# A change to a kernel

A Trainium2 kernel in Tile. Each change is traced through the code before it is run; then its result is given, and at the end why.

## The inputs

From the reference program:

~~~python
D_MODEL = 1024
BATCH = 1
SEQ = 512
DEPTH = 2
HEAD_DIM = 64
FOX_HEADS = 8
NSA_HEADS = 8
NSA_KV_HEADS = 2
NSA_GROUP = NSA_HEADS // NSA_KV_HEADS
CMP_BLOCK = 32
CMP_STRIDE = 16
CMP_HIDDEN = 4 * HEAD_DIM
SEL_BLOCK = 64
SEL_TOPK = 16
WINDOW = 512
Q_BLOCK = 128
ROPE_THETA = 500000.0
ROPE_DIM = HEAD_DIM // 4
D_FF = 4 * D_MODEL
RMS_EPS = 1e-6
FORGET_BIAS_INIT = 3.0
FORCE_SCORE = 1e6
NEG_BIG = -1e30
FOX_W = FOX_HEADS * HEAD_DIM
NSA_W = NSA_HEADS * HEAD_DIM
KV_W = NSA_KV_HEADS * HEAD_DIM
SPLITS = (FOX_W, FOX_W, FOX_W, FOX_HEADS, NSA_W, 6 * KV_W, 3 * NSA_HEADS, D_MODEL, D_MODEL)
D_IN = sum(SPLITS)
kernel_name = 'hybrid_fox_nsa_block'
_drawn_inputs = setup_inputs
def setup_inputs(seed: int = 0) -> dict:
    key = jax.random.key(seed)
    ks = jax.random.split(key, 17)
    f32 = jnp.float32
    nrm = lambda k, shape, fan_in: jax.random.normal(k, shape, f32) * fan_in ** -0.5
    return {
        'x': jax.random.normal(ks[0], (BATCH, SEQ, D_MODEL), f32),
        'norm_mix': 1.0 + 0.02 * jax.random.normal(ks[1], (DEPTH, D_MODEL), f32),
        'w_in': nrm(ks[2], (DEPTH, D_MODEL, D_IN), D_MODEL),
        'b_forget': FORGET_BIAS_INIT + 0.1 * jax.random.normal(ks[3], (DEPTH, FOX_HEADS), f32),
        'cmp_pos': 0.02 * jax.random.normal(ks[4], (DEPTH, 2, CMP_BLOCK, HEAD_DIM), f32),
        'cmp_w1': nrm(ks[5], (DEPTH, 2, CMP_BLOCK * HEAD_DIM, CMP_HIDDEN), CMP_BLOCK * HEAD_DIM),
        'cmp_b1': 0.02 * jax.random.normal(ks[6], (DEPTH, 2, CMP_HIDDEN), f32),
        'cmp_w2': nrm(ks[7], (DEPTH, 2, CMP_HIDDEN, HEAD_DIM), CMP_HIDDEN),
        'cmp_b2': 0.02 * jax.random.normal(ks[8], (DEPTH, 2, HEAD_DIM), f32),
        'w_o_fox': nrm(ks[9], (DEPTH, FOX_W, D_MODEL), FOX_W),
        'w_o_nsa': nrm(ks[10], (DEPTH, NSA_W, D_MODEL), NSA_W),
        'w_out': nrm(ks[11], (DEPTH, D_MODEL, D_MODEL), D_MODEL),
        'norm_mlp': 1.0 + 0.02 * jax.random.normal(ks[12], (DEPTH, D_MODEL), f32),
        'w_up': nrm(ks[13], (DEPTH, D_MODEL, D_FF), D_MODEL),
        'w_down': 0.5 * nrm(ks[14], (DEPTH, D_FF, D_MODEL), D_FF),
        'norm_final': 1.0 + 0.02 * jax.random.normal(ks[15], (D_MODEL,), f32),
    }
def setup_inputs(seed=0):
    import zlib
    import numpy as np
    out = dict(_drawn_inputs(seed))
    spreads = {}
    factors = {'norm_mix': 6.233,
     'b_forget': 3.511,
     'cmp_pos': 8.0,
     'cmp_b1': 8.0,
     'cmp_b2': 7.141,
     'norm_mlp': 3.565,
     'norm_final': 2.855}
    for name, (base, spread) in spreads.items():
        noise = np.random.default_rng([zlib.crc32(name.encode()), seed]).standard_normal(out[name].shape)
        drawn = base * np.exp(spread * noise) if base else spread * noise
        out[name] = __import__('jax').numpy.asarray(drawn.astype(out[name].dtype))
    for name, factor in factors.items():
        out[name] = (out[name] * factor).astype(out[name].dtype)
    return out
~~~

## The kernel

This version passes the check below. Parts that the changes do not touch are left out, as marked.

~~~python
from collections import deque
from contextlib import ExitStack
import numpy as np
import concourse.bacc as bacc
import concourse.bass as bass
import concourse.tile as tile
from concourse import mybir
from concourse.bass_utils import run_bass_kernel_spmd
F32 = mybir.dt.float32
F32R = mybir.dt.float32r
AF = mybir.ActivationFunctionType
OP = mybir.AluOpType
AX = mybir.AxisListType
L = 2
D = 1024
T = 512
KT = D // 128
NB = T // 128
HD = 64
NEG = -1e30
BIG = 3.0e38
SWAP = [8, 9, 10, 11, 12, 13, 14, 15, 0, 1, 2, 3, 4, 5, 6, 7] + list(range(16, 32))
C_QA, C_KA, C_VA, C_F, C_QB = 0, 512, 1024, 1536, 1544
C_KC, C_VC, C_KS, C_VS, C_KW, C_VW = (2056 + 128 * i for i in range(6))
C_G, C_GA, C_GB = 2824, 2848, 3872
COLS = dict(b1=4, b2k=1, pos_k=16, pos_v=16, w2k=256, w2v=128, bf=8, b2v=64)
OFF, N_SMALL = {}, 0
# ... lines 28 to 30 left out
CONST = dict(ident=128, tri=128, mask=512, cmask=128, rowv=4, ccmp=64, scmp=64)
COFF, N_CONST = {}, 0
# ... lines 33 to 35 left out
def rope_tables(pos):
    inv = np.float32(500000.0) ** (-np.arange(8, dtype=np.float32) / np.float32(8))
    ang = pos.astype(np.float32)[:, None] * inv.astype(np.float32)[None, :]
    cos, sin = np.cos(ang).astype(np.float32), np.sin(ang).astype(np.float32)
    c = np.ones((HD, len(pos)), np.float32)
    s = np.zeros((HD, len(pos)), np.float32)
    c[:8], c[8:16] = cos.T, cos.T
    s[:8], s[8:16] = -sin.T, sin.T
    return np.concatenate([c, c]), np.concatenate([s, s])
def constants():
# ... lines 46 to 51 left out
    t["mask"] = m
    q = np.arange(NB)[None, :] * 128 + p[:, None]
    end = np.arange(32) * 16 + 31
    ok = (end[None, None, :] <= q[:, :, None]) & (np.arange(32) < 31)[None, None, :]
# ... lines 56 to 61 left out
def col_blocks(w):
    k, m = w.shape
    return np.ascontiguousarray(w.reshape(k // 128, 128, m // 128, 128).transpose(2, 1, 0, 3))
def row_chunks(w):
    return np.ascontiguousarray(w.reshape(4, 2, 128, w.shape[1]).transpose(0, 2, 1, 3))
def layout(a):
# ... lines 68 to 70 left out
    for l in range(L):
# ... lines 72 to 89 left out
        wup.append(col_blocks(a["w_up"][l]))
        wdn.append(col_blocks(a["w_down"][l][3072:])[:, :, [0, 2, 4, 6, 1, 3, 5, 7]])
        b = a["w_down"][l][:3072].reshape(6, 4, 128, 4, 2, 128)
        wd2.append(b.transpose(0, 3, 2, 4, 1, 5).reshape(6, 4, 128, 1024))
        w1.append(a["cmp_w1"][l].reshape(2, 8, 2, 128, 256).transpose(0, 1, 3, 2, 4))
        s = {}
        s["b1"] = a["cmp_b1"][l].reshape(2, 2, 128).transpose(2, 1, 0).reshape(128, 4)
        s["b2k"] = np.tile(a["cmp_b2"][l, 0], 2)[:, None]
        for n, i in (("pos_k", 0), ("pos_v", 1)):
            s[n] = a["cmp_pos"][l, i].reshape(16, 2, 64).transpose(1, 2, 0).reshape(128, 16)
        k2 = a["cmp_w2"][l, 0].reshape(2, 128, 64).transpose(1, 0, 2)
        s["w2k"] = np.concatenate([k2, k2], axis=2).reshape(128, 256)
        s["w2v"] = a["cmp_w2"][l, 1].reshape(2, 128, 64).transpose(1, 0, 2).reshape(128, 128)
        s["bf"] = np.broadcast_to(a["b_forget"][l], (128, 8))
        s["b2v"] = np.broadcast_to(a["cmp_b2"][l, 1], (128, 64))
        small.append(np.concatenate([s[n] for n in COLS], axis=1))
    st = lambda v: np.ascontiguousarray(np.stack(v), dtype=np.float32)
    d["wb"], d["wva"], d["wg2"], d["wo"] = st(wb), st(wva), st(wg2), st(wo)
    d["wout"], d["wup"], d["wdn"], d["wd2"], d["w1"], d["small"] = (
        st(v) for v in (wout, wup, wdn, wd2, w1, small))
    c = constants()
    d["const"] = np.ascontiguousarray(np.concatenate([c[n] for n in CONST], axis=1), dtype=np.float32)
    gains = [a["norm_mix"][0], a["norm_mlp"][0], a["norm_mix"][1], a["norm_mlp"][1], a["norm_final"]]
    d["gain"] = np.ascontiguousarray(np.stack(gains).reshape(5 * 8, 128).T, dtype=np.float32)
    cq, sq = rope_tables(np.arange(T))
    d["rope"] = np.ascontiguousarray(np.stack([cq, sq], axis=1))
    return d
def run(*gens):
    for g in gens:
        for _ in g:
            pass
class Body:
    def __init__(self, ctx, tc, nc, a):
        self.tc, self.nc, self.a = tc, nc, a
        P = lambda name, bufs, **kw: ctx.enter_context(tc.tile_pool(name=name, bufs=bufs, **kw))
        self.cp = P("cp", 1)
        self.sb = P("sb", 1)
        self.ps = P("ps", 2, space=bass.MemoryType.PSUM)
        self.dp = P("dp", 1, space=bass.MemoryType.DRAM)
    BUFS = dict(raw=2, wh=2, wl=2, u2=8, o2=8, va=4, t2=12, kd=2, kk=1, zz=4, pt=10, long=2, q2=3, vn=1, e=2, cp=2, a4=1, tmp=3,
                hl=2, r=1, crs=1, zc=4, tt=1, tf=1, small=1, cc=1, s4=6, big=1, g4=2)
    TINY = dict(s4=(4, 12), sm=(4, 8), g4=(4, 2), s16=(16, 2), s32=(32, 5), z=(32, 1), th=(96, 1), gates=(96, 1))
    def t(self, tag, shape, dt=F32, name=None):
        if tag in self.TINY:
            n, bufs = self.TINY[tag]
            o = self.offset[tag] + self.turns[tag] % bufs * n
            self.turns[tag] += 1
            v = self.tiny[:, o:o + int(np.prod(shape[1:]))]
            return v.rearrange("p (a b c) -> p a b c", a=shape[1], b=shape[2]) if len(shape) == 4 else \
                v.rearrange("p (a b) -> p a b", a=shape[1]) if len(shape) == 3 else v
        n = int(np.prod(shape[1:]))
        if tag in ("tmp", "small") and n < T:
            v = self.sb.tile([128, T], dt, name=name or tag, tag=tag, bufs=self.BUFS[tag])[:, :n]
            if len(shape) > 2:
                v = v.rearrange("p (a b) -> p a b", a=shape[1])
            if len(shape) > 3:
                raise ValueError(shape)
            return v
        bufs = self.BUFS[tag]
        if tag in self.LOCAL:
            tag += self.part
        return self.sb.tile(shape, dt, name=name or tag, tag=tag, bufs=bufs)
    LOCAL = "kd", "kk", "q2", "vn", "hl", "zz", "pt", "t2", "zc", "tt"
    part = "a0"
    def p(self, tag):
        if tag == "O":
            self.bank_o ^= 1
            if self.bank_o == self.held:
                self.bank_o ^= 1
            return self.O[:, self.bank_o]
        return self.ps.tile([128, 512], F32, name="ps_" + tag, tag=tag, bufs=2)
    bank_o, held = 0, None
    def fetch(self):
        if self.plan and self.plan[0] is not None:
            src, n, *tag = self.plan.popleft()
            tag = tag[0] if tag else self.raws.popleft() if self.raws else "raw"
            raw = self.t(tag, [128, 1024], name="raw")
            self.nc.sync.dma_start(raw[:, :n], src)
            self.loaded.append((raw, src, n))
    def convert(self):
        nc = self.nc
        if not self.loaded:
            self.fetch()
        if not self.loaded:
            return
        raw, src, n = self.loaded.popleft()
        if self.spots:
            h, lo = self.spots.popleft()
        else:
            h = self.t("wh", [128, 1024], F32R)
            lo = self.t("wl", [128, 1024], F32R)
        nc.scalar.copy(h[:, :n], raw[:, :n])
        nc.vector.tensor_tensor(lo[:, :n], raw[:, :n], h[:, :n].bitcast(F32), op=OP.subtract)
        self.split.append((h, lo, src, n))
        self.fetch()
    def weights(self, src, n=1024):
        if not self.split:
            self.convert()
        h, lo, s, m = self.split.popleft()
        assert str(s) == str(src) and m == n, (s, src, n)
        return h, lo
    def ahead(self):
        if not self.split:
            self.convert()
    spots = ()
    raws = deque()
    def gemm(self, ps, w, k0, xs, ks=8, start=True, stop=True):
        h, lo = w
        mm = self.nc.tensor.matmul
        for i in range(ks):
            xh, xl = xs[i]
            c = slice((k0 + i) * 128, (k0 + i + 1) * 128)
            mm(ps, h[:, c], xh, start=start and i == 0, stop=False)
            mm(ps, h[:, c], xl, start=False, stop=False)
            mm(ps, lo[:, c], xh, start=False, stop=stop and i == ks - 1)
            if i == self.LEAD:
                self.ahead()
            if i % 2 == 1:
                yield
    LEAD = 1
    def block(self, src, xs, done, tag="mm"):
        w = self.weights(src)
        ps = self.p(tag)
        yield from self.gemm(ps, w, 0, xs)
        done(ps)
    def two(self, tag, name, dt=F32R):
        t = self.t(tag, [128, 2, T], dt, name=name)
        return t[:, 0], t[:, 1]
    def make_u(self, x, g, k):
        nc = self.nc
        h, lo = self.two("u2", "u")
        nc.scalar.activation(h, x, AF.Copy, scale=g[:, k:k + 1])
        nc.vector.scalar_tensor_tensor(lo, x, g[:, k:k + 1], h.bitcast(F32), op0=OP.mult, op1=OP.subtract)
        return h, lo
    def sumsq(self, x, acc, last=False, behind=None):
        nc = self.nc
        n = x.shape[-1]
        s = self.t("zz" if last == "apart" else "tmp", [128, T], name="sq")[:, :n]
        if behind is not None:
            nc.scalar.copy(s[:, :1], behind[:, :1].bitcast(F32))
        nc.scalar.activation(s, x, AF.Square)
        if not acc:
            self.sums = 0
            return [s]
        self.sums += 1
        if self.sums == 6 and len(acc) == 1:
            self.table(AF.Sqrt, s)
        if last == "apart":
            return acc + [s]
        o = self.t("tmp", [128, T], name="acc")[:, :n]
        (nc.vector if last else nc.gpsimd).tensor_tensor(o, s, acc[0], op=OP.add)
        return [o] + acc[1:]
    def table(self, f, after):
        self.nc.scalar.activation(self.t("s4", [128, 1], name="warm"), after[:, :1], f)
    def rstd(self, acc, tags=("O", "O"), wait=iter(()), exp=True, copy=True, R=None):
        nc = self.nc
        n = acc[0].shape[-1] // 128
        ps = self.p(tags[0])
        for i, t in enumerate(acc):
            for b in range(n):
                nc.tensor.matmul(ps[:, 2 * b:2 * b + 2], t[:, b * 128:(b + 1) * 128], self.ones2,
                                 start=i == 0 and b == 0, stop=i == len(acc) - 1, skip_group_check=True)
        v, s, y, z = (self.t("s4", [128, NB], name=k)[:, :n] for k in "vsyz")
        nc.vector.tensor_scalar(v, ps[:, 0:2 * n:2], 1.0 / D, 1e-6, op0=OP.mult, op1=OP.add)
        if not copy:
            for _ in range(3):
                nc.tensor.matmul(ps[:, 128:256], v[:, :1].to_broadcast([128, 128]), self.ident, start=True, stop=True)
        nc.scalar.activation(s, v, AF.Sqrt)
        if exp:
            self.table(AF.Exp, s)
        nc.vector.reciprocal(y, s)
        nc.vector.tensor_mul(z, y, y)
        nc.vector.scalar_tensor_tensor(z, z, -0.5, v, op0=OP.mult, op1=OP.mult)
        rc = self.t("g4", [128, NB], name="rcol")[:, :n]
        nc.vector.scalar_tensor_tensor(rc, z, 1.5, y, op0=OP.add, op1=OP.mult)
        for _ in range(2):
            next(wait, None)
        rows = [self.p(tag)[:, :128 * n] for tag in tags[1:]]
        for ps in rows:
            for b in range(n):
                nc.tensor.matmul(ps[:, b * 128:(b + 1) * 128], rc[:, b:b + 1].to_broadcast([128, 128]), self.ident,
                                 start=True, stop=True)
        if R is None:
            R = self.t("r", [128, T], name="R")[:, :128 * n]
        nc.scalar.copy(R, ps)
        return (R, rc) if copy else (rows[0], R)
    def token_proj(self, srcs, n, banks, u):
        mm = self.nc.tensor.matmul
        for c in range(4):
            first = len(srcs[c]) == 2
            parts = []
            for j in range(2):
                x = None
                if len(u) <= 2 * c + j:
                    x = self.first_u(u, 2 * c + j)
                if x is not None and not first:
                    self.acc = self.sumsq(x, self.acc, True)
                if first:
                    h, lo = self.weights(srcs[c][j], n)
                    parts.append((h[:, :n], lo[:, :n]))
                    self.acc = self.sumsq(x, self.acc, True, behind=h)
            if not first:
                h, lo = self.weights(srcs[c][0], 2 * n)
                if n == 512 and c == 1:
                    self.setup(len(srcs[0]) == 2)
                parts = [(h[:, j * n:(j + 1) * n], lo[:, j * n:(j + 1) * n]) for j in range(2)]
            for j in range(2):
                uh, ul = u[2 * c + j]
                h, lo = parts[j]
                first, last = c == 0 and j == 0, c == 3 and j == 1
                for b in range(NB):
                    s = slice(b * 128, (b + 1) * 128)
                    mm(banks[b][:, :n], uh[:, s], h, start=first, stop=False)
                    mm(banks[b][:, :n], uh[:, s], lo, start=False, stop=False)
                    mm(banks[b][:, :n], ul[:, s], h, start=False, stop=last)
                if j == 0:
                    self.ahead()
                yield
    def roped(self, ps):
        nc = self.nc
        sh = self.t("tmp", [128, T])
        nc.vector.stream_shuffle(sh, ps, SWAP)
        o = self.t("tmp", [128, T])
        nc.vector.tensor_mul(o, ps, self.CRS[:, 0])
        nc.vector.tensor_tensor(sh, sh, self.CRS[:, 1], op=OP.mult)
        nc.vector.tensor_tensor(o, o, sh, op=OP.add)
        return o
    def scaled(self, ps):
        o = self.t("tmp", [128, T])
        self.nc.vector.tensor_mul(o, ps, self.R)
        return o
    def hilo(self, x, scale):
        nc = self.nc
        hl = self.t("hl", [128, 2, T], F32R)
        nc.scalar.activation(hl[:, 0], x, AF.Copy, scale=scale)
        nc.vector.scalar_tensor_tensor(hl[:, 1], x, scale, hl[:, 0].bitcast(F32), op0=OP.mult, op1=OP.subtract)
        return hl
    def k_pair(self, x, kd=None):
        hl = self.hilo(x, 1.0)
        if kd is None:
            t = self.t("kd", [128, 2, 2, T], F32R)
            kd = [t[:, 0], t[:, 1]]
        for e in range(2):
            for f in range(2):
                self.nc.sync.dma_start(kd[e][f * 64:(f + 1) * 64].bitcast(F32),
                                         hl[e * 64:(e + 1) * 64].bitcast(F32))
        return kd
    def q_pair(self, x, fox=False, keep=None):
        hl = self.hilo(x, 0.125)
        if keep is not None:
            keep.append(hl)
        q2 = self.t("q2", [128, 2, T], F32R)
        for e in range(2):
            for f in range(2):
                self.nc.sync.dma_start(q2[f * 64:(f + 1) * 64, e].bitcast(F32),
                                         hl[e * 64:(e + 1) * 64, f].bitcast(F32))
        if not fox:
            return q2
        qx = self.two("o2", "qx")
        for e, t in enumerate(qx):
            if self.late:
                self.nc.gpsimd.tensor_copy(t[64:128, :1], self.rc[64:128, :1])
            self.nc.gpsimd.memset(t[64:128].bitcast(F32), 0.0)
            self.nc.gpsimd.memset(t[64:66].bitcast(F32), 1.0)
            self.nc.sync.dma_start(t[:64].bitcast(F32), hl[e * 64:(e + 1) * 64, 0].bitcast(F32))
        return q2, qx
    def scores(self, u):
        nc = self.nc
        q, k = u["q"](), u["k"]()
        E = self.t("e", [128, 1536], name="E")
        sm = self.t("s4", [128, NB], name="sm")
        u["E"] = []
        for i in range(NB):
            n = 128 * (i + 1)
            w = max(n, 256)
            ps = self.p("S")
            qs = q[:, i * 128:(i + 1) * 128]
            nc.tensor.matmul(ps[:, :w], qs, k[:, 0, :w], start=True, stop=False)
            if "qx" in u:
                qs = u["qx"]()[:, i * 128:(i + 1) * 128]
            nc.tensor.matmul(ps[:, :w], qs, k[:, 1, :w], start=False, stop=True)
            e = E[:, 64 * i * (i + 1):64 * (i + 1) * (i + 2)]
            mx = self.t("s4", [128, 1], name="mx")
            nc.vector.tensor_tensor_reduce(e, ps[:, :n], self.mask[:, T - n:], -1.0, BIG, OP.add, OP.min, mx)
            nc.scalar.activation(e, e, AF.Exp, bias=mx, scale=-1.0, accum_out=sm[:, i:i + 1])
            u["E"].append(e)
            yield
        r = self.t("s4", [128, NB], name="rr")
        nc.vector.reciprocal(r, sm)
        if "gate" in u:
            nc.vector.tensor_mul(r, r, u["gate"]())
        for i in range(NB):
            e = u["E"][i]
            nc.vector.tensor_scalar(e, e, r[:, i:i + 1], None, op0=OP.mult)
    def transposes(self, u):
        nc = self.nc
        E = u["E"]
        u["pt"] = []
        for g in range(3):
            ps = self.p("PT")
            todo = self.PT_BLOCKS[g]
            for j, (i, b) in enumerate(todo):
                nc.tensor.transpose(ps[:, j * 128:(j + 1) * 128], E[i][:, b * 128:(b + 1) * 128], self.ident)
            n = 128 * len(todo)
            h, lo = (self.t("t2", [128, T], F32R, name=k) for k in ("pth", "ptl"))
            nc.scalar.copy(h[:, :n], ps[:, :n])
            nc.vector.tensor_sub(lo[:, :n], ps[:, :n], h[:, :n].bitcast(F32))
            u["pt"].append((h, lo))
            yield
    def values(self, u):
        nc = self.nc
        O = self.p("O")
        pt = u["pt"]
        for b, g, o, n in ((0, 0, 0, 512), (1, 1, 0, 384), (2, 2, 0, 256), (3, 2, 256, 128)):
            for f in range(2):
                nc.tensor.matmul(O[:, T - n:], u["v"](b), pt[g][f][:, o:o + n], start=b == 0 and f == 0,
                                 stop=b == 3 and f == 1)
            yield
        u["after"](O)
    def out_half(self, O, o, e):
        nc = self.nc
        t = self.t("tmp", [128, T])
        s, f = slice(64 * e, 64 * e + 64), slice(64 * (1 - e), 64 * (1 - e) + 64)
        nc.scalar.copy(t[s], O[f])
        nc.vector.tensor_add(o[s], O[s], t[s])
    def out_pair(self, o):
        nc = self.nc
        h, lo = self.two("o2", "o")
        nc.scalar.copy(h, o)
        nc.vector.tensor_sub(lo, o, h.bitcast(F32))
        return h, lo
# ... lines 421 to 444 left out
    def pair_scores(self, u):
        nc = self.nc
        q, kk, br, e, other = u["q"](), u["kk"](), u["br"], u["e"], u["other"]
        E = self.t("e", [128, 1536], name="E")
# ... lines 449 to 451 left out
        def soft(un, ps, e, i):
            n = 128 * (i + 1)
            mx = self.t("s4", [128, 1], name="mx")
            nc.vector.tensor_tensor_reduce(e, ps, self.mask[:, T - n:], -1.0, BIG, OP.add, OP.min, mx)
            nc.scalar.activation(e, e, AF.Exp, bias=mx, scale=-1.0, accum_out=un["sm"][:, i:i + 1])
            un["E"].append(e)
# ... lines 458 to 479 left out
    PT_BLOCKS = ([(0, 0), (1, 0), (2, 0), (3, 0)], [(1, 1), (2, 1), (3, 1)], [(2, 2), (3, 2), (3, 3)])
# ... lines 481 to 498 left out
    def pair_values(self, u):
# ... lines 500 to 504 left out
        O, br, pt = u["O"], u["br"], u["pt"]
        if br == 0:
            O[0] = self.O.rearrange("p b (e q) -> p b e q", e=2)
        O = O[0]
# ... lines 509 to 518 left out
    def compress(self, kc, vc, small, l):
        nc, a = self.nc, self.a
        A = []
# ... lines 522 to 537 left out
        def load(c):
            for i, raw in enumerate(self.two("o2", "w1", F32) if c < 8 else ()):
                nc.sync.dma_start(raw, a["w1"][l, i, c].rearrange("p j m -> p (j m)"))
                loaded.append(raw)
# ... lines 542 to 560 left out
        pt = self.p("S")
        for c in range(2):
            nc.tensor.transpose(pt[:, c * 128:(c + 1) * 128], h[:, c * 128:(c + 1) * 128], self.ident)
        bias = self.t("s4", [128, 4], name="bias")
# ... lines 565 to 572 left out
        nc.scalar.activation(x3, x3, AF.Tanh, scale=float(np.sqrt(2.0 / np.pi)))
        G = self.t("tmp", [128, 4, 64], name="G")
        nc.vector.scalar_tensor_tensor(G, x3, 1.0, g, op0=OP.add, op1=OP.mult)
        G = G.rearrange("p (c i) n -> p c i n", c=2)
# ... lines 577 to 582 left out
        ps = self.p("S")
# ... lines 584 to 622 left out
        pt = self.p("PT")
# ... lines 624 to 641 left out
        pt = self.p("PT")
# ... lines 643 to 651 left out
    BUFS.update(s16=2, sm=8)
    def const(self, n, parts=128):
        return self.ct[:parts, COFF[n] - 128:COFF[n] - 128 + CONST[n]]
# ... lines 655 to 691 left out
    def forget_sums(self, ps):
        nc, p = self.nc, self.log_f
        for b in range(NB):
            lg = p[:, b * 8:(b + 1) * 8]
            s = slice(b * 128, (b + 1) * 128)
            for k in range(b):
                nc.tensor.matmul(ps[:8, s], p[:, k * 8:(k + 1) * 8], self.ones2[:, :1].to_broadcast([128, 128]), start=k == 0, stop=False)
            nc.tensor.matmul(ps[:8, s], lg, self.const("tri"), start=b == 0, stop=True)
        nc.scalar.copy(self.CC[0:8], ps[:8])
        nc.vector.tensor_sub(self.CC[32:40], ps[:8], self.CC[0:8].bitcast(F32))
    BUFS.update(th=1, s32=5, gates=1, z=1)
    def bank(self):
        return self.p(self.turn_tag())
    def turn_tag(self):
        self.turn += 1
        return ("mm", "S", "PT", "O")[self.turn % 4]
# ... lines 708 to 733 left out
    def layer(self, l, u):
# ... lines 735 to 737 left out
        va = [self.p(t) for t in ("S", "S", "PT", "PT")]
# ... lines 739 to 750 left out
        VF = []
# ... lines 752 to 759 left out
        VN = self.t("vn", [128, NB, 4, 128], F32R)
# ... lines 761 to 784 left out
        st, hl = {}, []
        def proj(i, key, fn, tag="mm"):
            def done(ps):
                st[key] = fn(ps)
            return self.block(wb[i], u, done, tag)
        def fox_unit(h):
# ... lines 791 to 794 left out
            def after(O):
                if e == 0:
                    st["oa", p] = self.t("zz", [128, T], name="o")
                self.out_half(O, st["oa", p], e)
                if e == 1:
                    st["oa", p] = self.out_pair(st["oa", p])
            un["after"] = after
            un["steps"] = self.scores, self.transposes, self.values
            return un
        def fox_proj(p, tags=("mm", "mm")):
            yield from proj(2 * p, ("ka", p), lambda ps: self.k_pair(self.scaled(ps)), tags[0])
            def queries(ps):
                q = self.q_pair(self.scaled(ps), True)
                if p == 0:
                    self.forget_sums(ps)
                return q
            yield from proj(2 * p + 1, ("qa", p), queries, tags[1])
            for e, k in enumerate(st["ka", p]):
                h = 2 * p + e
                nc.sync.dma_start(k[64:66, 1].bitcast(F32), self.CC[h:h + 33:32].bitcast(F32))
        def qproj(p):
            return proj(12 + p, ("qb", p), lambda ps: self.q_pair(self.roped(ps), keep=hl))
        def cmp_gen(hk):
            yield from self.cmp_probs(hk, hl)
        def fill1():
            yield from fox_proj(1)
            yield from proj(8, "kc", self.scaled)
            yield from proj(9, "vc", self.scaled)
            c = self.compress(st["kc"], st["vc"], small, l)
            rest = chain(fox_proj(2), fox_proj(3), proj(10, "ks", lambda ps: self.k_pair(self.roped(ps), kd=[t[:, 0] for t in KK])),
                         proj(11, "kw", lambda ps: self.k_pair(self.roped(ps), kd=[t[:, 1] for t in KK])), qproj(0))
            yield from alternate(c, rest)
            yield from qproj(1)
        self.pc = {}
        KK = self.t("kk", [128, 2, 2, 2, T], F32R)
        KK = [KK[:, 0], KK[:, 1]]
        run(fox_proj(0, ("PT", "PT")))
        self.attend([fox_unit(h) for h in range(8)], fill1(), self.FOX_FILL)
        MA = [self.t("va", [128, 2, T], name="ma") for _ in range(4)]
        ya = [st["oa", p] for p in range(4)]
        def nsa_pair(p):
            hk = p // 2
            O = [None]
# ... lines 838 to 851 left out
            def unit(br, e):
                return dict(br=br, e=e, p=p, hk=hk, O=O, after=after, ready=ready[br], kk=lambda: KK[hk],
                            q=lambda: st["qb", p][:, e], v=lambda b: VN[:, b, 2 * br + hk],
                            gate=lambda: gt[:, :, 1 + br, 2 * p + e],
                            steps=(self.pair_scores, self.pair_transposes, self.pair_values))
# ... lines 857 to 860 left out
        def half(kind, m, w):
            xs = ya if kind == 0 else yb
            ps = self.p("mm")
            yield from self.gemm(ps, w, 4 * (m % 2), xs, ks=4)
            st["y"] = ps
        def gate_tanh(ps, s=None):
            s = self.t("tmp", [128, T], name="gate") if s is None else s
            nc.vector.tensor_mul(s, ps, R)
            nc.scalar.activation(s, s, AF.Tanh, scale=0.5)
            return s
        def gated(m0):
            for m in (m0, m0 + 1):
                yield from proj(16 + m, ("ga", m), gate_tanh)
            w = self.weights(a["wo"][l, 0, m0 // 2].rearrange("p i c -> p (i c)"))
            for m in (m0, m0 + 1):
                yield from half(0, m, w)
                nc.vector.scalar_tensor_tensor(MA[m // 2][:, m % 2], st["ga", m], 1.0, st["y"],
                                               op0=OP.add, op1=OP.mult)
        def fill2():
# ... lines 880 to 887 left out
            for m in range(8):
                if m % 2 == 0:
                    t = self.two("o2", "gate", F32)
                yield from proj(24 + m, ("gb", m), lambda ps: gate_tanh(ps, t[m % 2]))
        self.e0 = self.tiny[:, 680:1192].rearrange("p (a b) -> p a b", a=4)
        self.attend([u for p in range(4) for u in nsa_pair(p)], fill2(), self.NSA_FILL)
        yb = [st["ob", p] for p in range(4)]
        mixed = []
        def mix():
            y = MA[len(mixed) // 2][:, len(mixed) % 2]
            h, lo = self.two("o2", "o")
            nc.scalar.activation(h, y, AF.Copy, scale=0.5)
            nc.vector.scalar_tensor_tensor(lo, y, 0.5, h.bitcast(F32), op0=OP.mult, op1=OP.subtract)
            mixed.append((h, lo))
        for m in range(8):
            if m % 2 == 0:
                w = self.weights(a["wo"][l, 1, m // 2].rearrange("p i c -> p (i c)"))
            if m == 0:
                first = [self.p(tag) for tag in ("mm", "S")]
                for k, ks in ((0, 3), (3, 1)):
                    for i, ps in enumerate(first):
                        run(self.gemm(ps, w, 4 * i + k, yb[k:], ks=ks, start=k == 0, stop=k == 3))
            if m < 2:
# ... lines 911 to 918 left out
        for m in range(4):
            mix()
        x = [self.t("pt", [128, 2, T], name="x") for _ in range(KT // 2)]
        x = [t[:, i] for t in x for i in range(2)]
        for k in range(KT):
# ... lines 924 to 935 left out
    PLAIN = 8
    def mlp(self, l, x, u, acc, gm):
        nc, a = self.nc, self.a
        self.part = f"m{l}"
        R = None
        pend = []
        acts = []
        def act(ps):
            t = self.t("tmp", [128, T])
            nc.vector.scalar_tensor_tensor(t, ps, 0.0, R, op0=OP.max, op1=OP.mult)
            h, lo = self.two("o2", "o")
            nc.scalar.activation(t, t, AF.Square)
            nc.scalar.copy(h, t)
            nc.vector.tensor_tensor(lo, t, h.bitcast(F32), op=OP.subtract)
            acts.append((h, lo))
        def down(c, m, w):
            ps = self.bank()
            yield from self.gemm(ps, w, 4 * (m % 2), acts[4 * c:4 * c + 4], ks=4)
            nc.vector.tensor_add(x[m], x[m], ps)
        def downs():
            for c in range(6):
                for m in range(8):
                    if m % 2 == 0:
                        w = self.weights(a["wd2"][l, c, m // 2])
                    yield lambda: run(down(c, m, w))
        S = Strassen(self, l, x, gm)
        D = downs()
        raws = [None] * 16
        g0 = self.PLAIN // 2
        S.load(g0)
        S.load(g0 + 1, third=False)
        for j in range(self.PLAIN):
            ps = self.bank()
            w = self.weights(a["wup"][l, j].rearrange("p k c -> p (k c)"))
            run(self.gemm(ps, w, 0, u))
            if R is None and j == 0:
                pend.append(ps)
                continue
            if R is None:
                R, _ = self.rstd(acc, (self.turn_tag(), self.turn_tag()))
# ... lines 976 to 1004 left out
            d()
        del self.LEAD
        return S.down(acts[24:])
    def out(self, x, f, acc, wait):
        nc, a = self.nc, self.a
        n = T // 2
        tags = [self.turn_tag() for _ in range(2 + f)]
        R, r = self.rstd(acc, tags, wait=wait, exp=False, copy=f == 0)
        def write():
            for k, w in ((0, 1), (6, 1), (1, 2), (7, 1), (3, 2), (5, 1)):
                y = self.t("t2", [128, 2, n], name="y")[:, :w]
                for j in range(w):
                    pool = f and k > 5
                    (nc.gpsimd if pool else nc.vector).tensor_tensor(
                        y[:, j], x[k + j][:, f * n:(f + 1) * n], r if pool else R, op=OP.mult)
                    if j + 1 < w:
                        yield
                (nc.scalar if f and k > 5 else nc.sync).dma_start(a["yT"][f, :, k:k + w], y)
                yield
        return write()
    FOX_FILL = 1.8
    NSA_FILL = 0.95
    WARM = 10
    def load_small(self, l):
        if l < L:
            self.small = self.tiny[:, 1192:1192 + N_SMALL]
            self.nc.sync.dma_start(self.small, self.a["small"][l])
    def first_u(self, u, k):
        x = self.x0[:, k]
        (self.nc.scalar if k == 1 else self.nc.sync).dma_start(x, self.a["xT"][k])
        u.append(self.make_u(x, self.gain[:, :8], k))
        return x
    def go(self):
        nc, a = self.nc, self.a
        self.turns = {k: 0 for k in self.TINY}
        self.offset, n = {}, 0
        for k, (w, bufs) in self.TINY.items():
            self.offset[k] = n
            n += w * bufs
        self.tiny = self.sb.tile([128, 1744], F32, name="tiny", tag="tiny", bufs=1)
        assert n <= 504
        self.gain = self.tiny[:, 504:544]
        self.ones2 = self.tiny[:, 544:546]
        self.O = self.ps.tile([128, 2, 512], F32, name="ps_O", tag="O", bufs=1)
        nc.scalar.dma_start(self.gain, a["gain"])
        nc.vector.memset(self.ones2, 1.0)
        ones = self.t("tmp", [128, 128], name="ones")
        nc.vector.memset(ones, 1.0)
        ps = self.p("PT")
        for _ in range(self.WARM):
            nc.tensor.matmul(ps[:, :128], ones, ones, start=True, stop=True)
        warm = self.t("s4", [128, 1], name="warm")
        nc.scalar.activation(warm, ones[:, :1], AF.Exp)
        self.xs = [self.dp.tile([128, T], F32, name=f"xs{k}") for k in range(KT)]
        self.x_src = [a["xT"][k] for k in range(KT)]
        self.x0 = self.t("kk", [128, KT, T], name="x")
        self.acc, u = [], []
        self.plan = deque(x for l in range(L) for x in self.order(l))
        self.loaded, self.split = deque(), deque()
        self.raws = deque(("e", "e"))
        for l in range(L):
            u = self.layer(l, u)
            self.x_src = self.xs
class Strassen:
    def __init__(self, body, l, x, gm):
        self.b, self.nc, self.l, self.x, self.gm = body, body.nc, l, x, gm
        self.raw, self.ops = {}, {}
        self.c, self.t, self.made = [], [], 0
    PARTS = [("a11", 0), ("a12", 0), ("a11", 1), ("a12", 1), ("s2", 0), ("s2", 1), ("s3", 0), ("s3", 1),
             ("a22", 0), ("a22", 1)]
    LATE = [("s1", 0), ("s1", 1), ("s4", 0), ("s4", 1)]
    def plan(self):
        if self.l + 1 < L:
            p = [(k, g + i) for g in (16, 18) for k, i in self.PARTS + self.LATE]
        else:
            p = [(k, g + i) for g in (16, 18) for k, i in self.PARTS]
            p += [("s1", 16), ("s1", 17), ("s4", 16), ("s1", 18), ("s4", 17), ("s1", 19), ("s4", 18), ("s4", 19)]
        return p
    def operands(self, n):
        b, nc = self.b, self.nc
        plan = self.plan()
        for k, g in plan[self.made:self.made + n]:
            self.made += 1
            r1, r2, s3 = self.raw[g]
            a11, a12, s1 = r1[:, :512], r1[:, 512:], r2[:, :512]
            src = dict(a11=a11, a12=a12, s2=a11, s4=a12, s1=s1, a22=r2[:, 512:], s3=s3)
            if k == "s2":
                nc.vector.tensor_tensor(a11, s1, a11, op=OP.add)
            h, lo = b.two("u2", "d")
            nc.scalar.copy(h, src[k])
            nc.vector.tensor_tensor(lo, src[k], h.bitcast(F32), op=OP.subtract)
            self.ops[k, g] = h, lo
            if g > 17 and k == "a11":
                nc.scalar.copy(s3[:, :1], self.x[1][:, :1])
                nc.vector.tensor_tensor(s3, a11, s1, op=OP.add)
            if g > 17 and k == "a12":
                nc.vector.tensor_tensor(s1, s1, r2[:, 512:], op=OP.add)
            if k == "s2":
                nc.gpsimd.dma_start(a12, a11, accum_op=OP.add)
            yield
    def combine(self, p):
        b, V = self.b, self.nc.vector
        v = self.c[p].rearrange("p a c -> p (a c)").rearrange("p (k c) -> p k c", c=256)
        t = b.t("tf" if p % 2 else "zz", [128, 4, 256], name="tf")
        V.tensor_tensor(t[:, 0:3:2], v[:, 0:4:3], v[:, 1:2].to_broadcast([128, 2, 256]), op=OP.subtract)
        for i, j, k in ((1, 0, 3), (3, 1, 2)):
            V.scalar_tensor_tensor(t[:, i], t[:, j], -1.0, v[:, k], op0=OP.mult, op1=OP.subtract)
        o = b.t(("tt", "kd", "long", "long")[p], [128, 4, 2, 256], F32R, name="tt")
        self.nc.scalar.copy(o[:, :, 0], t)
        V.tensor_tensor(o[:, :, 1], t, o[:, :, 0].bitcast(F32), op=OP.subtract)
        self.t.append(o)
    def down(self, acts):
        b, nc, x, l = self.b, self.nc, self.x, self.l
        V = nc.vector
        last = l + 1 == L
        lo, hi = slice(0, 256), slice(256, 512)
        half = lambda i, s: [(h[:, s], r[:, s]) for h, r in acts[i::2]]
        xs = dict(a11=half(0, lo), a12=half(1, lo), s4=half(1, hi))
        bank, u = {}, [None] * KT
        acc = [[], []] if last else []
        def side(k):
            if k not in xs:
                i = dict(s1=0, s2=1, s3=2, a22=3)[k]
                xs[k] = [(t[:, i, 0], t[:, i, 1]) for t in self.t]
            return xs[k]
        def product(k, g, onto=None):
            for _ in self.operands(1):
                pass
            ps = b.bank()[:, :256] if onto is None else onto
            w, r = self.ops.pop((k, g))
            mm = lambda o, *z, **kw: nc.tensor.matmul(o, *z, skip_group_check=True, **kw)
            for p, (xh, xl) in enumerate(side(k)):
                c = slice(p * 128, (p + 1) * 128)
                mm(ps, w[:, c], xh, start=onto is None and p == 0, stop=False)
                mm(ps, w[:, c], xl, start=False, stop=False)
                mm(ps, r[:, c], xh, start=False, stop=p == 3)
                if p % 2:
                    yield
            return ps
        def first(g):
# ... lines 1145 to 1155 left out
            for k, s in (("s3", hi), ("a22", lo)):
                for h in (g, g + 1):
                    yield from product(k, h, m[h])
                    V.tensor_tensor(x2[h][:, s], x2[h][:, s], m[h], op=OP.subtract)
                    if last and k == "a22":
                        finish(2 * h - 32, 0)
                        finish(2 * h - 31, 0)
        def second(todo):
            for k, h in todo:
                if k == "s1":
                    bank[h] = yield from product(k, h)
                    V.tensor_tensor(x[2 * h - 32][:, hi], x[2 * h - 32][:, hi], bank[h], op=OP.subtract)
                else:
                    yield from product(k, h, bank[h])
                    V.tensor_tensor(x[2 * h - 31][:, hi], x[2 * h - 31][:, hi], bank[h], op=OP.add)
                if last:
                    finish(2 * h - (32 if k == "s1" else 31), 1)
                else:
                    whole(2 * h - (32 if k == "s1" else 31))
        def finish(m, f):
            xm = x[m][:, f * 256:(f + 1) * 256]
            acc[f] = b.sumsq(xm, acc[f], "apart" if m > 5 - f else m > 4 - f)
            nc.scalar.activation(xm, xm, AF.Copy, scale=b.gain[:, 32 + m:33 + m])
        def whole(m):
            nonlocal acc
            acc = b.sumsq(x[m], acc, m == 7)
            u[m] = b.make_u(x[m], b.gain[:, 16 * l + 16:16 * l + 24], m)
            nc.scalar.dma_start(b.xs[m], x[m])
        self.load(18)
        self.load(19)
        if not last:
            b.load_small(l + 1)
            late = [[(k, g + i) for k, i in self.LATE] for g in (16, 18)]
            run(first(16), second(late[0]), first(18))
            spot = [b.t(k, [128, 1024], F32R) for k in ("wh", "wl")]
            nc.scalar.copy(spot[0][:, :1], x[6][:, :1])
            b.spots = deque([spot])
# ... lines 1193 to 1204 left out
    def prepare(self, R):
        b, nc = self.b, self.nc
        k12 = [b.t("kd", [128, 2, 2, 2, 256], F32R, name="t12") for _ in range(2)]
        k34 = [b.t("long", [128, 2, 2, 2, 256], F32R, name="t34") for _ in range(2)]
        k34 = [t[:, i] for t in k34 for i in range(2)]
        t = b.t("vn", [128, 2, 2, 2, 256], F32R, name="b1")
        k1 = [t[:, 0], t[:, 1]] + [b.t("q2", [128, 2, 2, 256], F32R, name="b1") for _ in range(2)]
        k22 = [b.t(tag, [128, 2, 2, 256], F32R, name="b22") for tag in ("q2", "hl")]
        t1, t2 = ([k12[p // 2][:, p % 2, i] for p in range(4)] for i in range(2))
        t3, t4 = ([k34[p][:, i] for p in range(4)] for i in range(2))
        n11, b21 = ([k1[p][:, i] for p in range(4)] for i in range(2))
        self.xs = [n11, t1, t2, t4, t3, b21, [k22[p // 2][:, p % 2] for p in range(4)]]
        V, A = nc.vector, nc.scalar
        f = lambda ap: ap.bitcast(F32)
        def rest(o, x, sign=1.0):
            if sign == 1.0:
                V.tensor_tensor(o[..., 1, :], x, f(o[..., 0, :]), op=OP.subtract)
            else:
                V.scalar_tensor_tensor(o[..., 1, :], x, sign, f(o[..., 0, :]), op0=OP.mult, op1=OP.subtract)
        for p in range(4):
            q = []
            for i in (p, p + 4):
                t = b.t("t2", [128, T], name="bs")
                V.scalar_tensor_tensor(t, self.x[i], self.gm[:, i:i + 1], R, op0=OP.mult, op1=OP.mult)
                q.append(t)
                yield
            (b11, b12), (x21, b22) = ((t[:, :256], t[:, 256:]) for t in q)
            t12, t34 = (b.t("t2", [128, 2, 256], name="ts") for _ in range(2))
            V.tensor_tensor(t12[:, 0], b12, b11, op=OP.subtract)
            V.tensor_tensor(t12[:, 1], b22, t12[:, 0], op=OP.subtract)
# ... lines 1235 to 1240 left out
            A.copy(o34[:, :, 0], t34)
            A.activation(n11[p][:, 0], b11, AF.Copy, scale=-1.0)
            A.copy(b21[p][:, 0], x21)
            A.activation(o22[:, 0], b22, AF.Copy, scale=-1.0)
            rest(o12, t12)
            yield
# ... lines 1247 to 1253 left out
    def source(self, g, i):
        a = self.b.a
        return (a["wup"][self.l, 2 * g + i] if g < 16 else a["wdn"][self.l, 2 * g + i - 32]).rearrange("p k c -> p (k c)")
    def load(self, g, third=True):
        b = self.b
        if g == 18:
            r = b.t("vn", [128, 2, 1024], name="raw")
            self.rest = [b.t("q2", [128, 2, 512], name="raw") for _ in range(3)]
            for t in [r] + self.rest[1:]:
                self.nc.scalar.copy(t[:, :, :1], self.c[3][:, :, :1])
# ... lines 1264 to 1268 left out
        elif g % 2:
            r2, r1, s3 = (b.t("va", [128, 1024], name="raw") for _ in range(3))
        else:
            r2, r1 = (b.t("e", [128, 1536], name="raw") for _ in range(2))
            s3 = r1[:, 1024:]
        r1, r2, s3 = self.raw[g] = r1[:, :1024], r2[:, :1024], s3[:, :512]
        if g > 17:
            self.nc.sync.dma_start(r1, self.source(g, 1))
            self.nc.sync.dma_start(r2, self.source(g, 0))
            return
        for i, t in enumerate((r2, r1)):
            self.nc.sync.dma_start(t, self.source(g, i))
            if t is r2:
                self.nc.gpsimd.dma_start(r2[:, :512], r2[:, 512:], accum_op=OP.add)
        if third:
            self.third(g)
    def third(self, g):
        b = self.b
        s3 = self.raw[g][2]
        self.nc.sync.dma_start(s3, self.source(g, 0)[:, :512])
        self.nc.gpsimd.dma_start(s3, self.raw[g][0][:, :512], accum_op=OP.add)
    def convert(self, g):
        if g == 16:
            yield from self.operands(7)
            return
        b, nc = self.b, self.nc
        r1, r2, s3 = self.raw.pop(g)
        a11, a12, s1, a22 = r1[:, :512], r1[:, 512:], r2[:, :512], r2[:, 512:]
        ops = self.ops[g] = []
        for i, src in enumerate((a11, s1, a11, a22, s3, a12, a12)):
            if i == 2:
                nc.vector.tensor_tensor(a11, s1, a11, op=OP.add)
            if i == 6:
                nc.vector.tensor_tensor(a12, a11, a12, op=OP.add)
            h, lo = b.two("u2", "s")
            nc.scalar.copy(h, src)
            nc.vector.tensor_tensor(lo, src, h.bitcast(F32), op=OP.subtract)
            ops.append((h, lo))
            yield
    def narrow(self, ps, g, i, new):
        h, lo = self.ops[g][i]
        mm = lambda o, *z, **kw: self.nc.tensor.matmul(o, *z, skip_group_check=True, **kw)
        for p in range(4):
            c = slice(p * 128, (p + 1) * 128)
            x = self.xs[i][p]
            mm(ps, h[:, c], x[:, 0], start=new and p == 0, stop=False)
            mm(ps, h[:, c], x[:, 1], start=False, stop=False)
            mm(ps, lo[:, c], x[:, 0], start=False, stop=p == 3)
    def product(self, ps, g, i, new):
        h, lo = self.ops[g][i]
        for p in range(4):
            c = slice(p * 128, (p + 1) * 128)
            x = self.xs[i][p]
            mm = lambda o, w, x, **kw: self.nc.tensor.matmul(o, w, x, skip_group_check=True, **kw)
            mm(ps, h[:, c], x.rearrange("p a c -> p (a c)"), start=new and p == 0, stop=False)
            mm(ps[:, :256], lo[:, c], x[:, 0], start=False, stop=p == 3)
    def unit(self, g, D, n, acts):
        b, nc = self.b, self.nc
        V, A = nc.vector, nc.scalar
        conv = self.convert(g + 1)
        places = iter({1: (1,), 2: (0, 1), 3: (0, 1, 2), 4: (0, 1, 2, 3)}.get(n, ()))
        place = [next(places, None)]
        here = iter(range(4))
        def between():
            if next(here) == place[0]:
                place[0] = next(places, None)
                next(D)()
        slim = g > 13
        def product(i, onto=None):
            ps = (b.bank()[:, :256] if slim else b.bank()) if onto is None else onto
            (self.narrow if slim else self.product)(ps, g, i, onto is None)
            return ps
        tag = "kd" if g > 13 else "o2"
        if slim:
            m = product(0)
            z = b.t("zc", [128, 2, 512], name="z")
            lo, hi = slice(0, 256), slice(256, 512)
            A.copy(z[:, 1, lo], m)
            next(conv, None)
            p5 = product(1)
            A.copy(z[:, 0, hi], p5)
            next(conv, None)
            between()
            product(2, m)
            A.activation(z[:, 1, hi], m, AF.Copy, scale=-1.0)
            next(conv, None)
            p4 = product(3)
            A.copy(z[:, 0, lo], p4)
            next(conv, None)
            between()
            product(4, m)
            v = z[:, 0].rearrange("p (k c) -> p k c", k=2)
            V.tensor_tensor(v, v, m[:, None, :].to_broadcast([128, 2, 256]), op=OP.add)
            self.act(z[:, 0], acts, tag)
            next(conv, None)
# ... lines 1364 to 1376 left out
        m = product(0)
        y = b.t("zz", [128, 2, 512], name="y")
        z = b.t("zz" if g < 12 else "zc", [128, 2, 512], name="z")
        A.copy(y[:, 0], m)
        next(conv, None)
# ... lines 1382 to 1385 left out
        product(2, m)
        A.activation(y[:, 1], m, AF.Copy, scale=-1.0)
        next(conv, None)
        p4 = product(3)
# ... lines 1390 to 1409 left out
    def halves(self, y, c):
        v = y.rearrange("p k (a c) -> p k a c", a=2)
        self.nc.vector.tensor_tensor(c.rearrange("p (k c) -> p k c", k=2), v[:, :, 0], v[:, :, 1], op=OP.add)
        return c
    def act(self, c, acts, tag):
        b, nc = self.b, self.nc
        if tag == "kd":
            if len(acts) % 2 == 0:
                self.late = b.t("kd" if len(acts) == 30 else "a4", [128, 4, T], F32R, name="ohl")
            h, lo = (self.late[:, len(acts) % 2 * 2 + i] for i in range(2))
        else:
# ... lines 1421 to 1424 left out
        nc.vector.tensor_tensor(lo, c, h.bitcast(F32), op=OP.subtract)
        acts.append((h, lo))
def chain(*gens):
    for g in gens:
        yield from g
def alternate(a, b):
    live = [a, b]
    while live:
        for g in list(live):
            try:
                next(g)
            except StopIteration:
                live.remove(g)
            else:
                yield
def build(arrays):
    nc = bacc.Bacc("TRN2", target_bir_lowering=False, num_devices=1, dynamic_dma_scratch_size=1024)
    a = {k: nc.dram_tensor(k, v.shape, mybir.dt.from_np(v.dtype), kind="ExternalInput").ap()
         for k, v in arrays.items()}
    a["yT"] = nc.dram_tensor("yT", (2, 128, KT, T // 2), F32, kind="ExternalOutput").ap()
    with tile.TileContext(nc, auto_bufs=True) as tc, ExitStack() as ctx:
        Body(ctx, tc, nc, a).go()
    return nc
def kernel(**inputs):
    arrays = layout({k: np.asarray(v) for k, v in inputs.items()})
    nc = build(arrays)
    r = run_bass_kernel_spmd(nc, [arrays], core_ids=[0])
    y = np.asarray(r.results[0]["yT"])
    return np.ascontiguousarray(y.transpose(0, 3, 2, 1)).reshape(1, T, D)
~~~

## The check

Each version is built for the chip and then run in the instruction-level simulator with its race detector on. The run must end, and the outputs must be finite and agree with the reference within bounds. A version can fail by a data race, a semaphore race, a deadlock, NaN or inf, wrong values, a read of memory that it has not written, or a refusal by the build. The simulator fills memory that was never written with NaN and refuses most reads of bytes that still belong to an earlier tile. Tile gives a tile its slot at its first write; tiles of one tag take their slots in the order in which the code first writes them, while other ready work may be reordered; a deadlock over slots is found when the kernel is built.

## Change 1, to the kernel above

~~~diff
--- before.py
+++ after.py
@@ -126,7 +126,7 @@
         self.sb = P("sb", 1)
         self.ps = P("ps", 2, space=bass.MemoryType.PSUM)
         self.dp = P("dp", 1, space=bass.MemoryType.DRAM)
-    BUFS = dict(raw=2, wh=2, wl=2, u2=8, o2=8, va=4, t2=12, kd=2, kk=1, zz=4, pt=10, long=2, q2=3, vn=1, e=2, cp=2, a4=1, tmp=3,
+    BUFS = dict(raw=2, wh=2, wl=2, o2=8, va=4, t2=12, kd=2, kk=1, zz=4, pt=10, long=2, q2=3, vn=1, e=2, cp=2, a4=1, tmp=3,
                 hl=2, r=1, crs=1, zc=4, tt=1, tf=1, small=1, cc=1, s4=6, big=1, g4=2)
     TINY = dict(s4=(4, 12), sm=(4, 8), g4=(4, 2), s16=(16, 2), s32=(32, 5), z=(32, 1), th=(96, 1), gates=(96, 1))
     def t(self, tag, shape, dt=F32, name=None):
@@ -137,6 +137,10 @@
             v = self.tiny[:, o:o + int(np.prod(shape[1:]))]
             return v.rearrange("p (a b c) -> p a b c", a=shape[1], b=shape[2]) if len(shape) == 4 else \
                 v.rearrange("p (a b) -> p a b", a=shape[1]) if len(shape) == 3 else v
+        if tag == "u2":
+            o = 16 + self.turns[tag] % 8 * 1024
+            self.turns[tag] += 1
+            return self.u2[:, o:o + 1024].rearrange("p (a b) -> p a b", a=2)
         n = int(np.prod(shape[1:]))
         if tag in ("tmp", "small") and n < T:
             v = self.sb.tile([128, T], dt, name=name or tag, tag=tag, bufs=self.BUFS[tag])[:, :n]
@@ -1041,7 +1045,9 @@
         for k, (w, bufs) in self.TINY.items():
             self.offset[k] = n
             n += w * bufs
-        self.tiny = self.sb.tile([128, 1744], F32, name="tiny", tag="tiny", bufs=1)
+        self.tiny = self.sb.tile([128, 1728], F32, name="tiny", tag="tiny", bufs=1)
+        self.u2 = self.sb.tile([128, 16 + 8 * 1024], F32R, name="u2", tag="u2", bufs=1)
+        self.turns["u2"] = 0
         assert n <= 504
         self.gain = self.tiny[:, 504:544]
         self.ones2 = self.tiny[:, 544:546]
@@ -1316,12 +1322,12 @@
             mm(ps, lo[:, c], x[:, 0], start=False, stop=p == 3)
     def product(self, ps, g, i, new):
         h, lo = self.ops[g][i]
-        for p in range(4):
-            c = slice(p * 128, (p + 1) * 128)
-            x = self.xs[i][p]
-            mm = lambda o, w, x, **kw: self.nc.tensor.matmul(o, w, x, skip_group_check=True, **kw)
-            mm(ps, h[:, c], x.rearrange("p a c -> p (a c)"), start=new and p == 0, stop=False)
-            mm(ps[:, :256], lo[:, c], x[:, 0], start=False, stop=p == 3)
+        mm = lambda o, *z, **kw: self.nc.tensor.matmul(o, *z, skip_group_check=True, **kw)
+        c = [slice(p * 128, (p + 1) * 128) for p in range(4)]
+        for p, x in enumerate(self.xs[i]):
+            mm(ps, h[:, c[p]], x.rearrange("p a c -> p (a c)"), start=new and p == 0, stop=False)
+        for p, x in enumerate(self.xs[i]):
+            mm(ps[:, :256], lo[:, c[p]], x[:, 0], start=False, stop=p == 3)
     def unit(self, g, D, n, acts):
         b, nc = self.b, self.nc
         V, A = nc.vector, nc.scalar
~~~

### Trace

1. The diff, in order.
 - `BUFS` loses `u2=8`.
 - `t` gains a branch for tag `u2`: a view of 1024 columns at `16 + turns % 8 * 1024` of one tile `self.u2`, shaped `p 2 512`.
 - `go` shrinks `tiny` from 1744 to 1728 columns, adds `self.u2` as `[128, 8208]` F32R, and starts `turns["u2"]` at 0.
 - `Strassen.product` splits one loop over p into two: four wide matmuls with `h`, then four narrow ones with `lo` onto `ps[:, :256]`.

2. Does `tiny` still hold its users? `TINY` sums to 48+32+8+32+160+32+96+96 = 504, which meets `assert n <= 504`. `gain` ends at 544, `ones2` at 546, `e0` at 1192. `N_SMALL` by `COLS` is 4+1+16+16+256+128+8+64 = 493, so `small` ends at 1685, under 1728. `setup` is left out, so a user above 1685 cannot be excluded, but none is printed.

3. Space. Before: 6976 bytes for `tiny` and 8·4096 = 32768 for `u2`, together 39744. After: 6912 + 32832 = 39744. The sum is unchanged, and both new sizes are multiples of 32 bytes.

4. Names. Is `turns["u2"]` or `self.u2` read before it is set? The first `u2` request comes from `make_u` or `operands`, inside `layer`, which `go` calls after both assignments. The printed requests all go through `two`, shape `[128, 2, T]` in F32R, so the fixed shape and dtype of the view fit. The last view ends at 16 + 8192 = 8208, exactly the tile's width. Columns 0 to 15 are never read through a view.

5. `product`. Trip p=0 wide: `start=new and p == 0` clears the bits of the bank and writes 512 columns. Trips p=1..3 add. Then the four narrow matmuls add to columns 0 to 255 with `start=False`. The Trainium skill (PSUM) says that a matmul without `first_mm` adds where the bit is set, and all 512 columns were set by the first one. TensorE matmuls finish in program order. The same eight terms are summed, in another order; rounding only. When `onto` is given, `new` is false and everything accumulates. No fault there.

6. Hazards on the single tile. Every access is an AP of a tile, so overlapping reads and writes get their order from the access history, in the order of the code. No race follows. But the meaning changes: formerly each request was a distinct tile whose first write waited for any free slot; now request n+8 is written over request n, whether or not the code reads n later. Does every request die before the eighth one after it?

7. Units g = 4 to 15. `convert(g+1)` makes seven operands, one after each `next(conv, None)`. With the operands of g at positions N to N+6, operand i of g+1 sits at N+7+i and lands on N+i-1. Trip 0: lands on N-1, already used. Trip 1: lands on N, used by `product(0)`. Trip 4: lands on N+3, used by `product(3)`. The printed products run 0,1,2,3,4 with a `next` after each. The tail of `unit` is left out, but here the ring has one place of slack. The beginning, where `u` gives way to `convert(4)`, lies in left-out lines of `mlp`.

8. Strassen tail in layer 0. Here two kinds share the ring: weight operands `b.two("u2", "d")` with short lives, and `u[m] = b.make_u(...)` from `whole`, which must live through layer 1. `convert(16)` runs `self.operands(7)`, so up to seven lead. Each `product` in `down` first does `self.operands(1)` and then pops one. The plan for l=0 is 14 operands for g=16 and 14 for g=18, 28 in all.

9. Count positions, operand 0 at position 0. `PARTS` names ten products for `first(16)`; its opening lines are left out, but its printed lines use one operand per product. After them operands 7 to 16 occupy positions 7 to 16. Then `second(late[0])`:
 - `product("s1", 16)` makes operand 17 at position 17; `whole(0)` puts `u[0]` at 18.
 - `s1` 17: operand 18 at 19, `u[2]` at 20.
 - `s4` 16: operand 19 at 21, `u[1]` at 22.
 - `s4` 17: operand 20 at 23, `u[3]` at 24.
 Then `first(18)`: operand 21 at 25, operand 22 at 26. Position 26 is congruent to 18 modulo 8, the place of `u[0]`.

10. Is `u[0]` read afterwards? `down` makes the list `u` for the next layer, and `u = self.layer(l, u)` passes it on. In layer 1 `token_proj` does `uh, ul = u[2 * c + j]`, and `proj` calls `block(wb[i], u, ...)`. Those reads are coded after the overwrite, so they do not get what `whole(0)` wrote.

11. Could the left-out lines save this? From `u[0]` on, seven more `u` requests follow (m = 2, 1, 3 and 4 to 7). That alone fills the ring, so a single operand request after `whole(0)` loses something still needed. `late[0]` contains three more products with `operands(1)` at once, and the g=18 operands follow. To avoid it all 28 operands would have to be made before `whole(0)`, which eight places could not hold for use either.

12. The operands suffer too. Operand 18 at position 19 is popped by the product that first makes operand 25 at position 29; position 27 (operand 23) has already replaced it. So the g=18 products in layer 0 multiply by wrong weights as well. In the old form the pool merely delayed the later first writes until earlier tiles were freed, so a code-order lead greater than the slots did no harm.

13. Nature of the failure. Each clobbering write waits for earlier reads, and each later read for the last write, so there is no race and no cycle. The bytes read were written, and belong to the same tile, so no stale-tile refusal. The stray values are finite weight halves of ordinary size; the scores subtract their extreme before `Exp`, so overflow is not suggested by the printed lines.

14. Weighing: steps 9 to 12 give a fault certain on every schedule, a ring that overwrites live `u[m]` and live operands. Space, names and `product` raise nothing ahead of it. The expected result is a finished run whose finite output differs widely from the reference.

Verdict before the run: it gives wrong values (chance of passing: 4 in 100).

### Result

The version produced NaN or inf.

~~~text
NonfiniteError: dt.float32@tiny_66_set+4:[[1728, 128], [1, 1]]_acted has 128 nonfinite elements, 100%
~~~

## Why change 1 failed

Another version passed the same check. Against the failing version (the hunks that bear on the fault; one other is left out):

~~~diff
--- before.py
+++ after.py
@@ -126,7 +126,7 @@
         self.sb = P("sb", 1)
         self.ps = P("ps", 2, space=bass.MemoryType.PSUM)
         self.dp = P("dp", 1, space=bass.MemoryType.DRAM)
-    BUFS = dict(raw=2, wh=2, wl=2, o2=8, va=4, t2=12, kd=2, kk=1, zz=4, pt=10, long=2, q2=3, vn=1, e=2, cp=2, a4=1, tmp=3,
+    BUFS = dict(raw=2, wh=2, wl=2, u2=8, o2=8, va=4, t2=12, kd=2, kk=1, zz=4, pt=10, long=2, q2=3, vn=1, e=2, cp=2, a4=1, tmp=3,
                 hl=2, r=1, crs=1, zc=4, tt=1, tf=1, small=1, cc=1, s4=6, big=1, g4=2)
     TINY = dict(s4=(4, 12), sm=(4, 8), g4=(4, 2), s16=(16, 2), s32=(32, 5), z=(32, 1), th=(96, 1), gates=(96, 1))
     def t(self, tag, shape, dt=F32, name=None):
@@ -137,10 +137,6 @@
             v = self.tiny[:, o:o + int(np.prod(shape[1:]))]
             return v.rearrange("p (a b c) -> p a b c", a=shape[1], b=shape[2]) if len(shape) == 4 else \
                 v.rearrange("p (a b) -> p a b", a=shape[1]) if len(shape) == 3 else v
-        if tag == "u2":
-            o = 16 + self.turns[tag] % 8 * 1024
-            self.turns[tag] += 1
-            return self.u2[:, o:o + 1024].rearrange("p (a b) -> p a b", a=2)
         n = int(np.prod(shape[1:]))
         if tag in ("tmp", "small") and n < T:
             v = self.sb.tile([128, T], dt, name=name or tag, tag=tag, bufs=self.BUFS[tag])[:, :n]
@@ -253,15 +249,14 @@
             for b in range(n):
                 nc.tensor.matmul(ps[:, 2 * b:2 * b + 2], t[:, b * 128:(b + 1) * 128], self.ones2,
                                  start=i == 0 and b == 0, stop=i == len(acc) - 1, skip_group_check=True)
-        v, s, y, z = (self.t("s4", [128, NB], name=k)[:, :n] for k in "vsyz")
+        v, y, z = (self.t("s4", [128, NB], name=k)[:, :n] for k in "vyz")
         nc.vector.tensor_scalar(v, ps[:, 0:2 * n:2], 1.0 / D, 1e-6, op0=OP.mult, op1=OP.add)
         if not copy:
             for _ in range(3):
                 nc.tensor.matmul(ps[:, 128:256], v[:, :1].to_broadcast([128, 128]), self.ident, start=True, stop=True)
-        nc.scalar.activation(s, v, AF.Sqrt)
+        nc.scalar.activation(y, ps[:, 0:2 * n:2], AF.Abs_reciprocal_sqrt, bias=self.eps, scale=1.0 / D)
         if exp:
-            self.table(AF.Exp, s)
-        nc.vector.reciprocal(y, s)
+            self.table(AF.Exp, y)
         nc.vector.tensor_mul(z, y, y)
         nc.vector.scalar_tensor_tensor(z, z, -0.5, v, op0=OP.mult, op1=OP.mult)
         rc = self.t("g4", [128, NB], name="rcol")[:, :n]
@@ -1045,15 +1040,15 @@
         for k, (w, bufs) in self.TINY.items():
             self.offset[k] = n
             n += w * bufs
-        self.tiny = self.sb.tile([128, 1728], F32, name="tiny", tag="tiny", bufs=1)
-        self.u2 = self.sb.tile([128, 16 + 8 * 1024], F32R, name="u2", tag="u2", bufs=1)
-        self.turns["u2"] = 0
+        self.tiny = self.sb.tile([128, 1744], F32, name="tiny", tag="tiny", bufs=1)
         assert n <= 504
         self.gain = self.tiny[:, 504:544]
         self.ones2 = self.tiny[:, 544:546]
         self.O = self.ps.tile([128, 2, 512], F32, name="ps_O", tag="O", bufs=1)
         nc.scalar.dma_start(self.gain, a["gain"])
         nc.vector.memset(self.ones2, 1.0)
+        self.eps = self.tiny[:, 546:547]
+        nc.vector.memset(self.eps, 1e-6)
         ones = self.t("tmp", [128, 128], name="ones")
         nc.vector.memset(ones, 1.0)
         ps = self.p("PT")
~~~

The cause is the ring `o = 16 + self.turns[tag] % 8 * 1024`. The code decides the case: a view carries no lifetime, so the ninth request overwrites the first even if it is still to be read.

Count from the first g=16 operand, at position 0. In `second(late[0])` each `product` makes operand k+7, then pops operand k. In `second(late[0])`, operand 18 at position 19 lands on operand 11 (position 11), which that same product is about to pop. `whole(2)` then puts `u[2]` at position 20, over operand 12, `("s4", 16)`. `u[1]` at 22 lands on operand 14, `("a11", 18)`. The products that pop operands 12 and 14 therefore multiply activations by `x * gain` instead of small weights, and the sums go into `x`.

Likely the message is the preload `self.table(AF.Exp, s)` in layer 1: `s` is the root mean square, and `Exp` exceeds fp32 above about 88. It reads `[128, 1]` of `s` in an `s4` slot, and column 4 is such a slot. The message does not name the activation.

The restored `u2=8` pool cures it, since a first write there waits for a free slot. `self.table(AF.Exp, y)` alone would only hide this overflow. The overwrite is in the program, so a chip would also compute wrongly.

The trace in hindsight. Step 13 went wrong: "The stray values are finite weight halves of ordinary size". It followed only weights as the stray data, landing on `u[m]` or on other weights. Step 9's own positions give the other: `u[2]` at 20 is congruent to operand 12 at 12, and operand 12 is popped by the next product. The step also took "the scores subtract their extreme before `Exp`" to cover every `Exp`. `self.table(AF.Exp, s)` subtracts nothing and is printed in `rstd`; in the passing kernel only a moderate root mean square keeps it finite. Step 14 inherits the error when it expects a finished run with finite output.

Steps 9 and 12 find the ring but not its first victim. Step 12 names operand 18 and the g=18 products; the first is operand 1, `("a12", 16)`, replaced at position 9 before its product, so g=16 products are wrong too.

The recounts in steps 2, 3 and 4 hold. No printed hunk of the passing version reverts the split loop in `product`, though one hunk is left out; by the order of its sums that loop is harmless, as step 5 says.

To carry over. When a rotating pool becomes views of one tile by a turn counter, list the requests of every kind with their last reads modulo the ring, in both directions of overwrite. Then follow the size of the wrong data to each unguarded `Exp`, table preloads included.
